# A change to a kernel

A Trainium2 kernel in raw Bass. Each change is traced through the code before it is run; then its result is given, and at the end why.

## The inputs

From the reference program:

~~~python
D_MODEL = 1024
BATCH = 1
SEQ = 512
DEPTH = 2
N_MIXERS = 2
N_A_LAYERS = (DEPTH + 1) // 2
N_B_LAYERS = DEPTH // 2
HG_EXPAND = 128
HG_HEADS = D_MODEL // HG_EXPAND
HG_KDIM = HG_EXPAND
HG_VDIM = D_MODEL // HG_HEADS
HG_CHUNK = 32
ATT_HEAD_DIM = 128
ATT_HEADS = D_MODEL // ATT_HEAD_DIM
DILATED_GROUPS = ((128, 1), (512, 4), (2048, 16))
N_GROUPS = len(DILATED_GROUPS)
ATT_QKV_COLS = N_GROUPS * 3 * ATT_HEADS * ATT_HEAD_DIM
ROPE_THETA = 500000.0
ROPE_DIM = ATT_HEAD_DIM // 4
D_FF = -(-(8 * D_MODEL) // (3 * 256)) * 256
NORM_EPS = 1e-6
ATT_HEADS_2 = 8
ATT_KV_HEADS = 2
ATT_HEAD_DIM_2 = 64
ATT_GROUP = ATT_HEADS_2 // ATT_KV_HEADS
WINDOW = 128
ATT_BLOCK = 128
ROPE_DIM_2 = ATT_HEAD_DIM_2 // 4
M_HEADS = 4
M_QK_DIM = 64
M_V_DIM = 128
M_CHUNK = 64
D_FF_2 = 4 * D_MODEL
EPS = 1e-6
ATT_Q_W = ATT_HEADS_2 * ATT_HEAD_DIM_2
ATT_KV_W = ATT_KV_HEADS * ATT_HEAD_DIM_2
M_QK_W = M_HEADS * M_QK_DIM
M_V_W = M_HEADS * M_V_DIM
D_IN = sum(IN_WIDTHS)
def setup_inputs(seed=0):
    out = dict(first_inputs(seed))
    for name, value in second_inputs(seed + 1).items():
        if name != "x":
            out[name + "_2"] = value
    return out
def setup_inputs(seed=0):
    import zlib
    import numpy as np
    out = dict(_drawn_inputs(seed))
    spreads = {}
    factors = {'norm_mix_2': 6.487,
     'att_q_norm_2': 8.0,
     'att_k_norm_2': 8.0,
     'att_sinks_2': 34.363,
     'm_head_norm_2': 8.0,
     'norm_ffn_2': 3.713}
    for name, (base, spread) in spreads.items():
        noise = np.random.default_rng([zlib.crc32(name.encode()), seed]).standard_normal(out[name].shape)
        drawn = base * np.exp(spread * noise) if base else spread * noise
        out[name] = jnp.asarray(drawn.astype(out[name].dtype))
    for name, factor in factors.items():
        out[name] = (out[name] * factor).astype(out[name].dtype)
    return out
~~~

## The kernel

This version passes the check below. Parts that the changes do not touch are left out, as marked.

~~~python
import concourse.bass as bass
import numpy as np
from concourse import mybir
from contextlib import ExitStack
F32 = mybir.dt.float32
F32R = mybir.dt.float32r
BF16 = mybir.dt.bfloat16
U16 = mybir.dt.uint16
I32 = mybir.dt.int32
ACT = mybir.ActivationFunctionType
ALU = mybir.AluOpType
AX = mybir.AxisListType.X
P = 128
S = 512
D = 1024
KT = D // P
TB = S // P
# ... lines 18 to 20 left out
ATT_HEADS, GROUPS = 8, 3
# ... lines 22 to 25 left out
SW_HEADS, SW_DIM = 8, 64
# ... lines 27 to 33 left out
def constants():
# ... lines 35 to 68 left out
    a_, r_ = np.arange(32), np.arange(4)
    tok = (4 * a_[None, :] + r_[:, None]).reshape(-1)
    qt, qa = tok[:, None], np.tile(a_, 4)[:, None]
    same4 = (qa - a_[None, :]) % 4 == 0
    dil = []
    for i in range(TB):
        keys = np.arange(-P if i else 0, P)[None, :]
        ok1 = np.concatenate([np.ones((P, 32 * i), bool), a_[None, :] <= qa], 1)
        ok2 = ok1 & np.tile(same4, (1, i + 1))
        dil += [n((keys <= qt) & (keys >= qt - P)), n(ok1), n(ok2)]
# ... lines 79 to 88 left out
    at, where = 0, {}
# ... lines 90 to 96 left out
    def take(self, sem, n=1):
        self.seen[sem] = self.seen.get(sem, 0) + n
        self.eng.wait_ge(sem, self.seen[sem])
# ... lines 100 to 103 left out
    def give(self, ins, sem, n=1):
        ins.then_inc(sem, n)
        self.given[sem] = self.given.get(sem, 0) + n
# ... lines 107 to 110 left out
def gemm_plan():
# ... lines 112 to 116 left out
    def ffn1(l):
        for half, n in enumerate(FF1_TILES):
# ... lines 119 to 123 left out
    add("at_v", 6, KT, "act")
# ... lines 125 to 140 left out
        g.update(c0=c, t0=t, inner0=inner, mine=freed[g["evictor"]], other=freed["dve" if g["evictor"] == "act" else "act"])
# ... lines 142 to 146 left out
def build(nc, a, out, where1, where2, where3, stop=None):
# ... lines 148 to 156 left out
    with ctx:
        hT = sb("hT", [P, KT, S])
        yT = sb("yT", [P, KT, S])
        with ExitStack() as room:
            junk, n_tokens = sb("squares_of_x", [P, TB, D], F32, room), sb("x_normed", [P, TB, D], F32, room)
# ... lines 162 to 180 left out
        with ExitStack() as room:
            hg_q, hg_f, hg_g = (sb(n, [P, 8, S], F32, room) for n in ("hg_q", "hg_f", "hg_g"))
            hg_v = sb("hg_v", [P, TB, D], F32, room)
# ... lines 184 to 188 left out
        with ExitStack() as room:
            at_v = sb("at_v", [P, TB, GROUPS * D], F32, room)
            at_qk = sb("at_qk", [P, 2, 2 * GROUPS, S], F32, room)
        with ExitStack() as room:
            gate = sb("gate", [P, 16, S], F32, room)
            with ExitStack() as sub:
# ... lines 195 to 197 left out
                with ExitStack() as sub2:
                    z_q = sb("z_q", [P, 4, S], F32, sub2)
                    z_v = sb("z_v", [P, TB, P], F32, sub2)
# ... lines 201 to 213 left out
        att_p, att_pt = [tmp[:, 0, :], tmp[:, 1, :]], [tmp[:, 2, :], tmp[:, 3, :]]
        att_o, att_rot = [tmp[:, 4, 0:P], tmp[:, 4, P:2 * P]], tmp[0:32, 5:7, :]
        win_p, win_pt = [tmp[:, 4, :], tmp[:, 5, :]], [tmp[:, 6, :], tmp[:, 7, :]]
# ... lines 217 to 221 left out
        X = ctx.enter_context(nc.psum_tensor("X", [P, 4, 512], F32))
# ... lines 223 to 245 left out
        hs = {k: sem("hgrn_" + k) for k in ("logs", "sums", "decays", "ready", "scores", "masked", "k_end", "k_end_transposed", "k_end_copied", "updates",
                                            "states", "output", "squares", "std", "normed", "transposed", "scaled", "done")}
        ms = {k: sem("mlstm_" + k) for k in ("softplus", "rows", "rows_exp", "rows_upper", "rows_split", "columns", "columns_copied", "k_transposed", "k_copied", "exponents", "weights_exp",
                                             "q_alone", "k_end", "scores", "decay", "weights", "q_decayed", "updates", "states",
                                             "output", "squares", "variance", "std", "normed", "transposed", "done")}
        ws = {k: sem("window_" + k) for k in ("q_squares", "k_squares", "q_sums", "k_sums", "q_std", "k_std", "q_scaled", "q_rotated", "k_rotated", "k_ready",
                                              "scores", "maximum", "weights", "normalized", "transposed", "copied", "output", "done", "sinks")}
        s_gate = sem("gates_ready")
        at = {k: sem("attention_" + k) for k in ("rotated", "scores", "maximum", "weights", "transposed", "copied",
                                                 "output", "scaled", "output_transposed", "done")}
        s_rope1, s_back, s_res, s_out = sem("first_rope_done"), sem("result_transposed"), sem("result_ready"), sem("result_written")
        c1 = lambda k: con1[:, where1[k][0]:where1[k][1]]
        ident, ones, halves, freq, sign, q8 = (c1(k) for k in ("ident", "ones", "half", "freq", "sign", "q8"))
        mk = lambda k, lo, hi: masks[:, where3[k][0] + lo:where3[k][0] + hi].bitcast(BF16)
        identb = mk("identb", 0, P)
        rhs_a, rows_b = tmp[:, 0, 0:P], tmp[:, 0, P:2 * P]
        flat = lambda t: t.rearrange("p a s -> p (a s)")
        x_view = flat(yT[:, :, :]).rearrange("p (b n) -> p b n", b=TB)
        Xf = flat(X[:, :, :])
        u_full = flat(n_tokens[:, :, :]).rearrange("p (k s) -> p k s", k=KT)
        out_view = X[:, 2:4, :].rearrange("p b (i c) -> p (b i) c", c=256)
        banks, banksf = (X, G), (Xf, flat(G[:, :, :]))
        LBC, HNG, MHN = 104, 112, 120
        NMIX, NFFN, QN, KN = 64, 80, 96, 98
        A1, C1, A2, C2 = 0, 8, 16, 24
        blk = lambda j: slice(j * P, (j + 1) * P)
        PASSES = ((0, 0), (0, 1), (1, 0))
        SUM_COLS = 96
        sums_of = lambda bank: bank[:, 0:TB * SUM_COLS].rearrange("p (j c) -> p j c", c=SUM_COLS)
        z_run = lambda *parts: [(sum(n for _, n in parts[:i]), first, n) for i, (first, n) in enumerate(parts)]
        Z_COLUMNS = (z_run((Z["q_a"], 512)), z_run((Z["k_a"], P), (Z["o_m"], P), (Z["q_m"], 256)), z_run((Z["k_m"], 512)),
                     z_run((Z["v_m"] + 256, 256), (Z["v_a"], P), (Z["if"], 2 * M_HEADS)), z_run((Z["o_m"] + P, 3 * P)))
        ATT_TILES, ATT_TICKS = ATT_HEADS * TB, 24
        def att_width(i):
            return (256 if i else P), 32 * (i + 1)
        def att_mask(i):
            lo = sum(sum(att_width(j)) + 32 * (j + 1) for j in range(i))
            return lo, lo + att_width(i)[0] + 64 * (i + 1)
        def att_start(t):
# ... lines 285 to 291 stand in the diff
        Z_TICKS, ZG_TICK, BR_TICK = 80, 40, 72
        WIN_UNITS = 2 * SW_HEADS
        def z_tick(T):
            if T < ZG_TICK:
                return "z", T // 8, T % 8 // 4, T % 4
            if T < BR_TICK:
                return "zg", (T - ZG_TICK) // 8, T % 8 // 4, T % 4
            return "br", (T - BR_TICK) // 4, 0, T % 4
        def z_ended(T):
            if not 8 <= T - 1 < Z_TICKS:
                return None
            kind, b, s, m = z_tick(T - 1)
            return (kind, b, m) if kind == "br" or s == 1 else None
        M_SPLIT = {BR_TICK + 3: (4, 5), BR_TICK + 7: (6,), Z_TICKS + 4: (7,)}
        def win_start(u):
            return 26 + 2 * u
        def win_at(T, after):
            return [u for u in range(WIN_UNITS) if win_start(u) + after == T]
        def head_start(h):
            return 62 + 4 * h
        def heads_at(T, after):
            return [h for h in range(M_HEADS) if head_start(h) + after == T]
        def keys_of(i):
            return (i - 1, i) if i else (0,)
        def m_bank(c):
            return (2, c // 2) if c % 2 else (c // 6, c // 2 % 3)
# ... lines 318 to 340 left out
        TAILS = {"hg_out": "ffn_in00", "ffn_out01": "at_v", "at_out": "ffn_in10", "ffn_out11": "z0",
                 "mo0": "ff_in00", "ff_out01": "z1", "mo1": "ff_in10"}
        HEADS = set(TAILS.values())
        half = [slice(0, 256), slice(256, 512)]
# ... lines 345 to 350 left out
        def summed_tile(name, b, m):
            if name in HEADS and b == 0 and name != "at_v":
# ... lines 353 to 385 left out
        def source(name, s, b, k0, k1):
            rows = lambda w: w.rearrange("(t p) n -> p t n", p=P)[:, k0:k1, :]
            one = lambda w, n=512, off=0: [(0, rows(w)[:, :, bass.ds(b * 512 + off, n)])]
            if name == "hg":
                kind, hf = HG[b]
                return [(0, rows(a["hgrn_w_in"][0])[:, :, bass.ds(D * "qfvg".index(kind) + 512 * hf, 512)])]
# ... lines 392 to 395 left out
            if name == "at_v":
                return [(0, rows(a["attn_w_in"][0])[:, :, (b // 2) * 3 * D + 2 * D + (b % 2) * 512:][:, :, 0:512])]
# ... lines 398 to 425 left out
        def _(sp):
# ... lines 427 to 441 left out
            for p, b in enumerate(FIRST_ADA):
# ... lines 443 to 455 left out
            for name in order:
                g = plan[name]
                if name == "at_v":
# ... lines 459 to 496 left out
        def _(act):
# ... lines 498 to 530 left out
            def norm_tail(name):
# ... lines 532 to 550 left out
                def deviation(hf, bank):
                    n.take(s_sqd)
                    j = slice(2 * hf, 2 * hf + 2)
                    n.give(sc.activation(rstd[:, 0, j], sums_of(X[:, bank, :])[:, j, 0], ACT.Sqrt, bias=EPS, scale=1.0 / D), s_std)
# ... lines 555 to 557 left out
                def sum_squares(hf, i):
# ... lines 559 to 562 left out
                    k = slice(4 + 2 * i, 6 + 2 * i)
# ... lines 564 to 571 left out
                def y_scale(k, cols):
                    n.give(sc.activation(yT[:, k, cols], yT[:, k, cols], ACT.Identity, scale=mix[:, c0 + 8 + k:c0 + 9 + k]), s_yout)
                def new_h_squares(hf, i):
# ... lines 575 to 578 left out
                    k = slice(4 + 2 * i, 6 + 2 * i)
# ... lines 580 to 620 left out
                else:
                    n.own(s_first)
                    sum_squares(0, 0)
                    y_scale(0, slice(0, 512))
                    y_scale(1, slice(0, 512))
                    sum_squares(0, 1)
                    y_scale(2, slice(0, 512))
                    deviation(0, 0)
                    y_scale(3, slice(0, 512))
# ... lines 630 to 676 left out
            n.give(sc.activation(rstd[:, 0, :], stat[:, 0:TB], ACT.Sqrt, bias=EPS, scale=1.0 / D), st["std"])
# ... lines 678 to 703 left out
            def hgrn(T):
                Dc, Di = (lambda h: hg_g[:, h % 4, :]), (lambda h: hg_g[:, 4 + h % 4, :])
                for hf in range(2):
                    four = slice(4 * hf, 4 * hf + 4)
# ... lines 708 to 730 left out
                for h in hg_at(T, 3):
                    n.take(hs["output"])
# ... lines 733 to 752 left out
                        hg_evict((T - 1) // 8, (T - 1) % 4)
                    hgrn(T)
                    if T < HG_TICKS and T % 4 == 2:
                        split("hg", T // 8, T % 8 // 4)
                    if T == 61:
                        act.wait_ge(s_inner, plan["hg"]["inner0"] + plan["hg"]["blocks"])
                        hg_upper(range(4))
                act.wait_ge(s_tile, plan["hg_out"]["t0"])
                hg_upper(range(4, KT))
            def hg_upper(ks):
                for k in ks:
                    n.take(hs["done"])
                    n.give(sc.copy(u_hi[:, k, :], hg_g[:, k, :]), s_uhi)
            def attention(T):
                for t in att_at(T, 2):
                    i, w0 = t % TB, att_width(t % TB)[0]
                    act.wait_ge(at["transposed"], t + 1)
                    nb, pt = w0 // P, att_pt[t % 2]
                    if i < TB - 1:
                        sc.copy(pt[:, 0:w0], X[:, 2, 0:w0])
                        ins = sc.copy(pt[0:32 * (i + 1), w0:w0 + 256], X[0:32 * (i + 1), 2, w0:w0 + 256])
                    else:
                        ins = sc.copy(pt, X[:, 2, :])
                    ins.then_inc(at["copied"], 1)
                for t in att_at(T, 1):
                    w = sum(att_width(t % TB)) + 32 * (t % TB + 1)
                    act.wait_ge(at["maximum"], t + 1)
# ... lines 780 to 786 stand in the diff
                        sc.copy(yT[:, h, :].rearrange("p (i a r) -> p i a r", i=TB, r=4), X[:, 3, :].rearrange("p (i r a) -> p i a r", i=TB, r=4)).then_inc(at["done"], 1)
                        n.made(at["done"], 1)
            def attention_tick(T):
                attention(T)
                p, tau = divmod(T - 1, ATT_TICKS)
                b, s, m = tau // 8, tau % 8 // 4, tau % 4
                if 0 <= p < 4 and s == 1:
                    g = plan[f"at_qk{p}"]
                    par, place = att_place(b, m)
                    if p:
                        act.wait_ge(at["scores"], 8 * p - 4 + 4 * par)
                    evicted(g, b, m, lambda: sc.copy(at_qk[:, par, place, :], G[:, m, :]))
                p, tau = divmod(T, ATT_TICKS)
                b, s, m = tau // 8, tau % 8 // 4, tau % 4
                if p < 4 and m == 2:
                    split(f"at_qk{p}", b, s)
                ks = {93: range(0, 4), 100: range(4, 6), 107: range(6, 7), att_last: range(7, 8)}.get(T, ())
                if T == 93:
                    act.wait_ge(s_inner, plan["at_qk3"]["inner0"] + plan["at_qk3"]["blocks"])
                elif T == 100:
                    act.wait_ge(s_tile, plan["at_out"]["t0"])
                for k in ks:
                    act.wait_ge(at["done"], k + 1)
                    n.own(at["done"])
                    n.give(sc.copy(u_hi[:, k, :], yT[:, k, :]), s_uhi)
            def window_keys(T, l):
                if T == 10:
                    act.wait_ge(s_free["act"], plan[f"z{l}"]["mine"] + 4)
                    n.give(sc.activation(tmp[:, 0:4, :], z_q[:, :, :], ACT.Square), ws["q_squares"])
                elif T in (12, 13):
                    i = 2 * (T - 12)
                    n.take(ws["q_sums"])
                    n.give(sc.activation(tmp[:, i:i + 2, :], X[:, i:i + 2, :], ACT.Sqrt, bias=EPS, scale=1.0 / SW_DIM), ws["q_std"])
                elif T == 14:
                    act.wait_ge(s_free["act"], plan[f"z{l}"]["mine"] + 5)
                    n.give(sc.activation(tmp[:, 4, :], z_k[:, 0, :], ACT.Square), ws["k_squares"])
                elif T == 16:
                    n.take(ws["k_sums"])
                    n.give(sc.activation(tmp[:, 4, :], X[:, 0, :], ACT.Sqrt, bias=EPS, scale=1.0 / SW_DIM), ws["k_std"])
                elif T == 24:
                    n.take(ws["k_rotated"])
                    n.take(ws["q_scaled"])
                    for kv in range(2):
                        for a_ in range(2):
                            ins = sc.copy(tmp[64 * a_:64 * a_ + 64, kv, :], z_k[64 * kv:64 * kv + 64, 0, :])
                    n.give(ins, ws["k_ready"])
            def window(T, l):
                for u in win_at(T, 4):
                    n.take(ws["transposed"])
                    w = 2 * P * len(keys_of(u % 4))
                    n.give(sc.copy(win_pt[u % 2][:, 0:w], X[:, 2, 0:w]), ws["copied"])
                for u in win_at(T, 1):
                    c = 12 * (u % 2)
                    n.take(ws["maximum"])
                    for a_ in range(2):
# ... lines 842 to 848 stand in the diff
            def m_gates(T):
                if T == 41:
                    act.wait_ge(s_free["act"], z_freed[0])
                    n.give(sc.activation(row[0], z_if[:, 1, :], ACT.Abs), s_act)
                    n.own(s_act)
                    n.give(sc.activation(row[0], row[0], ACT.Exp, scale=-1.0), s_act)
                    n.own(s_act)
                    n.give(sc.activation(row[0], row[0], ACT.Ln, bias=1.0), ms["softplus"])
                elif T == 51:
                    n.take(ms["rows"])
                    sc.copy(cosT[32:32 + M_HEADS, :], z_if[:, 0, :])
                    sc.activation(cosT[64:64 + M_HEADS, :], row[1], ACT.Exp)
                    sc.activation(cosT[96:96 + M_HEADS, :], row[3], ACT.Exp, scale=-1.0)
                    sc.activation(row[0], row[0], ACT.Exp)
                    n.give(sc.activation(srow[:, 6, :], srow[:, 5, :], ACT.Exp), ms["rows_exp"])
                elif T == 53:
                    sc.copy(sel_r[:, :], sel4[0:M_HEADS, :])
                    n.give(sc.copy(max_hi[:, :], row[2]), ms["rows_upper"])
                elif T == 58:
                    n.own(ms["rows_exp"])
                    n.give(sc.copy(decay_hi[:, :], row[0]), ms["rows_upper"])
            z_freed = [0]
            def gate_sigmoids(T, l):
                if T == 64:
                    act.wait_ge(s_free["act"], plan[f"zg{l}"]["mine"] + 8)
                    n.give(sc.activation(z_om[:, :, :], z_om[:, :, :], ACT.Sigmoid), s_gate)
# ... lines 875 to 881 left out
            def mlstm(T):
                for pr in range(2):
                    if T == 61 + pr:
                        n.take(ms["k_transposed"])
                        n.give(sc.copy(tmp[:, (4, 6)[pr], :], X[:, 1 + pr, :]), ms["k_copied"])
# ... lines 887 to 891 left out
                for h in heads_at(T, 5):
                    n.take(ms["output"])
# ... lines 894 to 898 left out
            def z_ticks(l):
                z_freed[0] = plan[f"z{l}"]["mine"] + 20
                for T in range(8, Z_TICKS):
# ... lines 902 to 906 left out
                    if T == BR_TICK - 3:
                        act.wait_ge(s_inner, plan[f"zg{l}"]["inner0"] + plan[f"zg{l}"]["blocks"])
                        act.wait_ge(ws["done"], n.given[ws["done"]])
# ... lines 910 to 922 left out
            def m_split(T):
                for k in M_SPLIT.get(T, ()):
                    n.take(ms["done"])
                    n.give(sc.copy(u_hi[:, k, :], yT[:, k, :]), s_uhi)
            def z_evict(l, kind, b, m):
# ... lines 928 to 939 left out
                elif b == 3:
                    evicted(g, b, m, lambda: sc.copy(z_vm[:, m, 2:4, 0:P], G[:, m, 0:256].rearrange("p (h d) -> p h d", h=2)),
                            lambda: sc.copy(z_v[:, m, :], G[:, m, 256:256 + P]),
# ... lines 943 to 949 left out
            for name in order:
# ... lines 951 to 967 left out
                elif name == "at_v":
                    linear(name, lambda g, b: [evicted(g, b, m, lambda: sc.copy(at_v[:, m, b * 512:b * 512 + 512], G[:, m, :])) for m in range(4)])
# ... lines 970 to 974 left out
                elif name.startswith("at_qk"):
                    p = int(name[-1])
                    for T in range(ATT_TICKS * p, ATT_TICKS * (p + 1) if p < 3 else att_last + 1):
# ... lines 978 to 1010 left out
        def _(dve):
# ... lines 1012 to 1093 left out
            def boundary(name):
# ... lines 1095 to 1119 left out
                def reciprocal(hf):
                    n.take(s_std)
                    j = slice(2 * hf, 2 * hf + 2)
                    n.give(v.reciprocal(rstd[:, 1, j], rstd[:, 0, j]), s_rstd)
                def scaled(hf, i):
# ... lines 1125 to 1130 left out
                    k = slice(4 * i, 4 * i + 4)
                    n.give(tt(yT[:, k, half[hf]], yT[:, k, half[hf]], wide(hf, 4), ALU.mult), s_dve)
                def added(hf, k0, k1):
                    n.own(s_dve)
                    k = slice(k0, k1)
                    n.give(tt(hT[:, k, half[hf]], hT[:, k, half[hf]], yT[:, k, half[hf]], ALU.add), s_h)
                def y_summed(hf, i):
                    k = slice(4 + 2 * i, 6 + 2 * i)
# ... lines 1139 to 1147 left out
                def added_sum(hf, i):
                    k = slice(4 + 2 * i, 6 + 2 * i)
# ... lines 1150 to 1364 left out
            def hg_gated(h):
                n.take(hs["scaled"])
                dve.wait_ge(s_free["act"], hg_landed("g", h))
                n.give(tt(hg_g[:, h, :], hg_q[:, h, :], hg_g[:, h, :], ALU.mult), hs["done"])
# ... lines 1369 to 1371 left out
            def hg_ticks():
                for T in range(HG_TICKS):
# ... lines 1374 to 1377 left out
                    elif T == 62:
                        n.own(hs["done"])
# ... lines 1380 to 1389 left out
                n.own(hs["done"])
# ... lines 1391 to 1393 left out
                n.own(hs["done"])
                hg_lower(7)
            def rope_tables():
                n.take(s_con, 48)
                two_pi = 2 * np.pi
                c_a = float(np.float32(6.28125))
                c_b = float((np.array([two_pi - c_a], np.float32).view(np.uint32) & np.uint32(0xFFFFF000)).view(np.float32)[0])
                c_c = float(np.float32(two_pi - c_a - c_b))
                magic = float(1.5 * 2 ** 23)
                link(v.tensor_copy(tmp[:, 0, :], sinT[:, :].bitcast(I32)))
                link(ts(tmp[:, 0, :], tmp[:, 0, :], freq, None, ALU.mult))
                link(ts(tmp[:, 1, :], tmp[:, 0, :], float(1 / two_pi), magic, ALU.mult, ALU.add))
                link(ts(tmp[:, 1, :], tmp[:, 1, :], -magic, None, ALU.add))
                for c in (c_a, c_b, c_c):
                    link(stt(tmp[:, 0, :], tmp[:, 1, :], -c, tmp[:, 0, :], ALU.mult, ALU.add))
                n.give(ts(tmp[:, 2, :], tmp[:, 0, :], 3.1415925, -3.1415925, ALU.min, ALU.max), d2a)
                n.take(a2d)
                link(ts(sinT[:, :], sinT[:, :], sign, None, ALU.mult))
                n.take(a2d)
            def rope(x, rot, mask, parts, tiles):
                wide = lambda t: t[0:parts, :].unsqueeze(1).broadcast_to([parts, tiles, S])
                link(v.stream_shuffle(rot, x, mask))
                tt(rot, rot, wide(sinT), ALU.mult)
                link(tt(x, x, wide(cosT), ALU.mult))
                return tt(x, x, rot, ALU.add)
            def attention(T):
                for t in att_at(T, 0):
                    w = sum(att_width(t % TB)) + 32 * (t % TB + 1)
                    c = 4 * (t % 2)
# ... lines 1423 to 1429 stand in the diff
                    ts(att_o[t % 2], X[:, t % 2, 0:P], stat[:, c + 3:c + 4], None, ALU.mult).then_inc(at["scaled"], 1)
            def rotation(p, b, j, part):
                swap = [(i + 16) % 32 for i in range(32)]
                par, place = att_place(b, 2 * j)
                x = at_qk[0:32, par, place:place + 2, :]
                wide = lambda t: t[0:32, :].unsqueeze(1).broadcast_to([32, 2, S])
                if part == 0:
                    dve.wait_ge(s_free["act"], plan[f"at_qk{p}"]["mine"] + 4 * b + 2 * j + 2)
                    if n.given.get(at["rotated"]):
                        n.own(at["rotated"])
                    link(v.stream_shuffle(att_rot, x, swap))
                    tt(att_rot, att_rot, wide(sinT), ALU.mult)
                else:
                    link(tt(x, x, wide(cosT), ALU.mult))
                    n.give(tt(x, x, att_rot, ALU.add), at["rotated"])
            def attention_tick(T):
                attention(T)
                for j in range(2):
                    for part in range(2):
                        p, tau = divmod(T - 7 - 2 * j - part, ATT_TICKS)
                        if 0 <= p < 4 and tau % 8 == 0:
                            rotation(p, tau // 8, j, part)
                            if (p, tau // 8, j, part) == (3, 2, 1, 1):
                                v.sem_inc(s_rope1, 1)
                p, tau = divmod(T, ATT_TICKS)
                if p < 4 and tau % 4 == 3:
                    split(f"at_qk{p}", tau // 8, tau % 8 // 4)
                ks = {93: range(0, 4), 100: range(4, 6), 107: range(6, 7), att_last: range(7, 8)}.get(T, ())
# ... lines 1458 to 1487 left out
            def window(T, l):
                for u in win_at(T, 2):
# ... lines 1490 to 1494 left out
                for u in win_at(T, 0):
# ... lines 1496 to 1550 left out
            def k_end(h):
                pr = h // 2
                for j in range(TB):
                    ins = ts(tmp[:, 3, blk(j)], z_km[:, j, pr * P:(pr + 1) * P], mcol[:, 16 + 4 * j + h:17 + 4 * j + h], None, ALU.mult)
                n.give(ins, ms["k_end"])
            def mlstm(T, l):
# ... lines 1557 to 1595 left out
                for h in heads_at(T, 7):
# ... lines 1597 to 1599 left out
                    n.give(stt(yT[:, 4 + h, :], X[:, 3, :], cols_a[:, MHN + 4 * l + h:MHN + 4 * l + h + 1], z_om[:, h, :],
                               ALU.mult, ALU.mult), ms["done"])
# ... lines 1602 to 1623 left out
            def m_split(T):
                for k in M_SPLIT.get(T, ()):
                    n.own(ms["done"])
# ... lines 1627 to 1641 left out
            for name in order:
# ... lines 1643 to 1673 left out
                elif name == "at_v":
                    linear(name, nothing)
                    rope_tables()
                elif name.startswith("at_qk"):
                    p = int(name[-1])
                    for T in range(ATT_TICKS * p, ATT_TICKS * (p + 1) if p < 3 else att_last + 1):
# ... lines 1680 to 1719 left out
        def _(pe):
            n = Counts(pe)
            mm, tr = nc.tensor.matmul, nc.tensor.transpose
# ... lines 1723 to 1741 left out
            def plain(name, b, x_hi, x_lo, tiles, x0, chunks, ms=range(4), tick=None):
                g = plan[name]
                for s in chunks:
# ... lines 1745 to 1748 left out
                    for m in ms:
# ... lines 1750 to 1765 left out
                        for part in (spec if isinstance(spec, list) else [None]):
                            for k in range(nk):
# ... lines 1768 to 1771 left out
                                for iw, ix in PASSES:
                                    first = kk == 0 and (iw, ix) == (0, 0) and (part is None or part is spec[0])
                                    last = kk == last_k and (iw, ix) == (1, 0)
                                    if part is None:
                                        c0, c1_ = spec or (m * P, m * P + P)
                                        ins = mm(G[0:c1_ - c0, m, :], w[iw][:, k, c0:c1_], xs[ix][:, x0(b) + kk, :],
                                                 start=first, stop=last, skip_group_check=True)
                                    else:
                                        tok, (c0, c1_), (o0, o1) = part
                                        ins = mm(G[:, m, o0:o1], tokens(xs[ix][:, kk, :], tok), w[iw][:, k, c0:c1_],
                                                 start=first, stop=last, skip_group_check=True)
# ... lines 1783 to 1786 left out
            def last_k_apart(name, b, x_hi, x_lo, x0, tick):
# ... lines 1788 to 1791 left out
                def step(m, k):
                    if m == 0:
                        pe.wait_ge(split_done, base + x0(b) + k + 1)
                    for iw, ix in PASSES:
                        ins = mm(G[:, m, :], w[iw][:, k, blk(m)], xs[ix][:, x0(b) + k, :], start=(k, iw, ix) == (0, 0, 0), stop=(k, iw, ix) == (3, 1, 0),
                                 skip_group_check=True)
# ... lines 1798 to 1807 left out
            def half_step(name, hf, s, m, k, b, x_hi, x_lo):
                g, slot, kk = plan[name], slot_of(name, b, s), 4 * s + k
                w, xs = (w_hi[slot], w_lo[slot]), (x_hi, x_lo)
                for iw, ix in PASSES:
                    ins = mm(half_tile(hf, m), w[iw][:, k, m * P:m * P + P], xs[ix][:, kk, half[hf]],
                             start=m % 2 == 0 and kk == 0 and (iw, ix) == (0, 0), stop=kk == g["ktiles"] - 1 and (iw, ix) == (1, 0),
                             skip_group_check=True)
# ... lines 1815 to 1871 left out
            def column_sums(bank, sq, js, start):
                for j in js:
                    ins = mm(X[:, bank, SUM_COLS * j:SUM_COLS * j + SUM_COLS], sq[:, blk(j)], ones[:, 0:SUM_COLS], start=start and j == 0, stop=True,
                             skip_group_check=True)
# ... lines 1876 to 1901 left out
            def spread(hf):
                n.take(s_rstd)
                for j in range(2 * hf, 2 * hf + 2):
                    ins = mm(X[:, 1 + 2 * hf, blk(j)], rstd[:, 1, j:j + 1].broadcast_to([P, P]), ident, start=True, stop=True, skip_group_check=True)
                n.give(ins, s_spread)
            def head(name, x_hi, x_lo, tiles):
# ... lines 1908 to 1912 left out
                for hf in range(2):
# ... lines 1914 to 1916 left out
                    for s in range(2):
# ... lines 1918 to 1927 left out
                        for k, ms in steps:
                            kk = 4 * s + k
                            pe.wait_ge(s_u, base + 8 * hf + kk + 1)
                            for m in ms:
                                if by_token:
                                    for iw, ix in PASSES:
                                        ins = mm(G[:, m, :], xs[ix][:, kk, blk(m)], w[iw][:, k, :], start=kk == 0 and (iw, ix) == (0, 0),
                                                 stop=kk == 7 and (iw, ix) == (1, 0), skip_group_check=True)
# ... lines 1936 to 1941 left out
                            done = ms[-1] == tiles_of[-1]
                            if hf and kk == 3 and done:
# ... lines 1944 to 1951 left out
                            elif kind == "d":
# ... lines 1953 to 1957 left out
                                elif kk == 5 and done:
                                    second_h_sums()
                                elif kk == 6 and not done:
# ... lines 1961 to 1963 left out
                            elif kk == 5 and done:
                                second_h_sums()
                            elif kk == 6 and not done:
                                spread(1)
            before = {b: plan[a_]["mine"] + 8 for a_, b in TAILS.items()}
            kind_before = {b: "s" if residual(a_) is None else "f" if a_.startswith("ffn_out") else "d" for a_, b in TAILS.items()}
            def ada_sum(i):
# ... lines 1971 to 1973 left out
                for q in range(4):
                    ins = mm(X[:, 3, SUM_COLS * q:SUM_COLS * q + SUM_COLS], accs[:, i % 2, blk(q)], ones[:, 0:SUM_COLS], start=True, stop=True,
                             skip_group_check=True)
# ... lines 1977 to 1985 left out
            def first_direct(p):
                pe.wait_ge(s_ada_first[p][0], 16)
                for q in range(4):
                    for k in range(ON_PE[p]):
                        mm(X[:, FIRST_SUMS[p], q:q + 1], first_raw[p][:, 0, k, blk(q)], cond[:, k:k + 1], start=q == k == 0, stop=False, skip_group_check=True)
            def first_sum(p):
                pe.wait_ge(s_astep, 8 * p + 8)
                for q in range(4):
                    ins = mm(X[:, FIRST_SUMS[p], q:q + 1], first_acc(p)[:, blk(q)], ones[:, 0:1], start=p not in ON_PE and q == 0, stop=True, skip_group_check=True)
                ins.then_inc(s_asum, 1)
            def first_block(x_hi, x_lo):
                def step(s, m, k):
                    w, xs = (w_hi[s], w_lo[s]), (x_hi, x_lo)
                    for iw, ix in PASSES:
                        ins = mm(G[:, m, :], w[iw][:, k, blk(m)], xs[ix][:, 4 * s + k, :], start=(s, k, iw, ix) == (0, 0, 0, 0),
                                 stop=(s, k, iw, ix) == (1, 3, 1, 0), skip_group_check=True)
# ... lines 2002 to 2051 left out
            def hgrn(T):
# ... lines 2053 to 2055 left out
                for h in hg_at(T, 0):
                    n.take(hs["ready"])
                    for j in range(TB):
                        ins = mm(X[:, 2, blk(j)], hg_f[:, h, blk(j)], hg_q[:, h, blk(j)], start=True, stop=True, skip_group_check=True)
# ... lines 2060 to 2063 left out
                for h in hg_at(T, 1):
                    n.take(hs["k_end_copied"])
                    n.take(hs["masked"])
                    if h:
                        pe.wait_ge(hs["normed"], h)
                    back = sum(hg_back(e) < T for e in range(HG_HEADS))
                    if back:
                        pe.wait_ge(hs["scaled"], back)
                    if h % 4 == 0:
                        pe.wait_ge(s_free["act"], hg_landed("v", h + 3))
                    for c in range(15):
                        r = slice(32 * (c % 4), 32 * (c % 4) + 32)
                        ins = mm(X[:, c % 4, blk(c // 4)], tmp[r, 1, blk(c // 4)], hg_v[r, c // 4, blk(h)],
                                 start=True, stop=True, skip_group_check=True)
                    n.give(ins, hs["updates"])
                for h in hg_at(T, 3):
                    n.take(hs["states"])
                    for j in range(TB):
                        mm(X[:, 0, blk(j)], tmp[:, 2 + h % 2, blk(j)], hg_v[:, j, blk(h)], start=j == 0, stop=False, skip_group_check=True)
                    for c in range(1, 16):
                        r = slice(32 * (c % 4), 32 * (c % 4) + 32)
                        ins = mm(X[r, 0, blk(c // 4)], hg_q[:, h, 32 * c:32 * c + 32], hg_state[:, c, :],
                                 start=False, stop=c == 15, skip_group_check=True, tile_position=(0, 32 * (c % 4)))
                    n.give(ins, hs["output"])
                for h in [h for h in range(HG_HEADS) if hg_back(h) == T]:
                    n.take(hs["normed"])
                    transposes(X[:, 1, :], lambda j: tmp[:, 5, blk(j)], TB, hs["transposed"])
# ... lines 2091 to 2097 stand in the diff
                        pe.wait_ge(at["done"], h)
                    ins = tr(X[:, 3, blk(i)], att_o[t % 2], ident)
                    if i == TB - 1:
                        ins.then_inc(at["output_transposed"], 1)
                for t in att_at(T, 0):
                    h, i = divmod(t, TB)
                    w0, w1 = att_width(i)
                    lo, hi = att_mask(i)
                    if i == 0:
                        pe.wait_ge(at["rotated"], 3 * h + 3)
                    if t >= 2:
                        pe.wait_ge(at["scaled"], t - 1)
                    q, k = (lambda g: at_qk[:, h % 2, 2 * g, :]), (lambda g: at_qk[:, h % 2, 2 * g + 1, :])
                    Sx = X[:, t % 2, :]
                    mm(Sx[:, 0:hi - lo], identb, mk("dil", lo, hi), start=True, stop=False, skip_group_check=True)
                    for g in range(GROUPS):
                        c0, c1_ = (w0 + w1 * (g - 1), w0 + w1 * g) if g else (0, w0)
                        for r in range(4):
                            keys = k(g)[:, r:P * i + P:4] if g else k(0)[:, P * i + P - w0:P * i + P]
# ... lines 2117 to 2122 stand in the diff
                    nb = w0 // P
                    pe.wait_ge(at["weights"], t + 1)
                    if t:
                        pe.wait_ge(at["copied"], t)
                    for j in range(nb):
                        tr(X[:, 2, blk(j)], att_p[t % 2][:, blk(j)], ident)
                    for g in (1, 2):
# ... lines 2130 to 2148 stand in the diff
                    if T in OUT_TICKS:
                        if T == OUT_TICKS[0]:
                            pe.wait_ge(s_free["act"], plan["at_out"]["other"])
                        plain("at_out", 0, u_hi, u_lo, None, lambda b: 0, range(1), ms=(OUT_TICKS.index(T),))
            def window_keys(T):
                if T in (11, 12):
                    if T == 11:
                        n.take(ws["q_squares"])
                    for t in range(2 * (T - 11), 2 * (T - 11) + 2):
                        ins = mm(X[:, t, :], halves, tmp[:, t, :], start=True, stop=True)
                    n.give(ins, ws["q_sums"])
                elif T == 15:
                    n.take(ws["k_squares"])
# ... lines 2162 to 2179 stand in the diff
                    if u == 0:
                        n.take(ws["k_ready"])
                        n.take(ws["q_rotated"], 2)
                    else:
                        n.take(ws["weights"])
                    for a_ in range(2):
                        mm(X[:, a_, 0:256], identb, mk("sw", 256 if i else 0, 512 if i else 256), start=True, stop=False, skip_group_check=True)
                    for a_ in range(2):
                        r = slice(64 * a_, 64 * a_ + 64)
# ... lines 2189 to 2197 stand in the diff
            def gate_columns(T):
                if T != 59:
                    return
                n.take(ms["rows_exp"])
                n.take(ws["weights"])
                for j in range(TB):
                    mm(X[:, 0, 68 * j:68 * j + 68], cosT[:, blk(j)], ident[:, 32:100], start=j == 0, stop=True, skip_group_check=True)
                for h in range(M_HEADS):
                    ins = mm(X[:, 0, 272 + 8 * h:280 + 8 * h], sel4[0:4, blk(h)], srow[:, 6, :], start=False, stop=True, skip_group_check=True)
                n.give(ins, ms["columns"])
            def mlstm(T):
                for pr in range(2):
                    if T == 60 + pr:
                        transposes(X[:, 1 + pr, :], lambda j: z_km[:, j, pr * P:(pr + 1) * P], TB, ms["k_transposed"])
                for h in heads_at(T, 6):
                    n.take(ms["normed"])
                    transposes(X[:, 3, :], lambda j: yT[:, 4 + h, blk(j)], TB, ms["transposed"])
                for h in heads_at(T, 4):
                    n.take(ms["states"])
                    n.take(ms["done"] if h else ws["done"])
                    W, qs = tmp[:, (0, 5)[h % 2], :], tmp[:, (2, 7)[h % 2], :]
                    for j in range(TB):
                        mm(out_view[:, j, 0:P + 1], W[:, blk(j)], z_vm[:, j, h, :], start=j % 2 == 0, stop=False, skip_group_check=True)
                    for c in range(1, 8):
                        r = slice(64 * (c % 2), 64 * (c % 2) + 64)
                        ins = mm(out_view[r, c // 2, 0:P + 1], qs[:, 64 * c:64 * c + 64], m_state[:, c - 1, :],
                                 start=False, stop=c == 7, skip_group_check=True)
                    n.give(ins, ms["output"])
                for h in heads_at(T, 0):
                    pr, sel = h // 2, sel_r[:, blk(h)]
                    if h == 0:
                        n.take(ms["columns_copied"])
                        n.take(ms["k_copied"])
                    mm(X[:, 0, :], identb, mk("ml", 0, 512), start=True, stop=False)
                    if h == 0:
                        n.take(ms["rows_split"])
                    mm(X[:, 0, :], sel, max_hi[:, :], start=False, stop=False)
                    n.give(mm(X[:, 0, :], sel, max_lo[:, :], start=False, stop=True), ms["exponents"])
                    n.take(ms["q_alone"])
                    for j in range(TB):
                        ins = mm(X[:, 1, blk(j)], tmp[:, (4, 6)[pr], blk(j)], tmp[:, 1, blk(j)], start=True, stop=True, skip_group_check=True)
                    n.give(ins, ms["scores"])
                for h in heads_at(T, 1):
# ... lines 2241 to 2243 left out
                    mm(X[:, 0, :], sel_r[:, blk(h)], decay_hi[:, :], start=True, stop=False)
                    n.give(mm(X[:, 0, :], sel_r[:, blk(h)], decay_lo[:, :], start=False, stop=True), ms["decay"])
                for h in heads_at(T, 2):
# ... lines 2247 to 2251 left out
                    for c in range(7):
                        r = slice(64 * (c % 2), 64 * (c % 2) + 64)
                        bank, i = m_bank(c)
                        ins = mm(X[:, bank, (P + 1) * i:(P + 1) * (i + 1)], tmp[r, 3, blk(c // 2)], z_vm[r, c // 2, h, :],
                                 start=True, stop=True, skip_group_check=True)
# ... lines 2257 to 2270 left out
            def value_tiles(b, m):
                return [(m if b < 2 else slice(m, S, 4), (0, 512), (0, 512))]
# ... lines 2273 to 2293 left out
            for name in order:
# ... lines 2295 to 2311 left out
                elif name == "at_v":
# ... lines 2313 to 2326 left out
                elif name.startswith("br"):
                    u_ready()
                    linear(name, u_hi, u_lo, x0=lambda b: 0 if b < 2 else 4, tick=lambda t: z_steps(BR_TICK + t) if t <= 8 else None)
                    n.take(ms["done"])
# ... lines 2331 to 2348 left out
def make(nc, inputs, stop=None):
# ... lines 2350 to 2354 left out
    arrays.update(in_con1=con1, in_con2=con2, in_masks=masks)
# ... lines 2356 to 2358 left out
    out = nc.dram_tensor("out", (1, S, D), F32, kind="ExternalOutput").ap()
# ... lines 2360 to 2368 left out
~~~

## The check

Each version is built for the chip and then run in the instruction-level simulator with its race detector on. The run must end, and the outputs must be finite and agree with the reference within bounds. A version can fail by a data race, a semaphore race, a deadlock, NaN or inf, wrong values, a read of memory that it has not written, or a refusal by the build. The simulator fills memory that was never written with NaN and refuses most reads of bytes that still belong to an earlier tile.

## Change 1, to the kernel above

~~~diff
--- before.py
+++ after.py
@@ -285,7 +285,7 @@
             return 18 + 12 * (t // TB) + 3 * (t % TB)
         def att_at(T, after):
             return [t for t in range(ATT_TILES) if att_start(t) + after == T]
-        att_last = att_start(ATT_TILES - 1) + 8
+        att_last = att_start(ATT_TILES - 1) + 7
         def att_place(b, m):
             tile_ = 4 * b + m
             return tile_ // 6, tile_ % 6
@@ -780,7 +780,7 @@
                     c = 4 * (t % 2)
                     sc.activation(att_p[t % 2][:, 0:w], X[:, t % 2, 0:w], ACT.Exp, bias=stat[:, c + 1:c + 2], scale=ATT_SCALE,
                                   accum_out=stat[:, c + 2:c + 3]).then_inc(at["weights"], 1)
-                for t in att_at(T, 7):
+                for t in att_at(T, 6):
                     if t % TB == TB - 1:
                         h = t // TB
                         act.wait_ge(at["output_transposed"], h + 1)
@@ -842,7 +842,7 @@
                         sc.activation(win_p[u % 2][:, 256 * a_:256 * a_ + 256], X[:, a_, 0:256], ACT.Exp,
                                       bias=stat[:, c + 2 + a_:c + 3 + a_], scale=SW_DIM ** -0.5, accum_out=stat[:, c + 4 + a_:c + 5 + a_])
                     n.give(sc.activation(stat[:, c + 6:c + 8], stat[:, c + 6:c + 8], ACT.Exp), ws["weights"])
-                for u in win_at(T, 6):
+                for u in win_at(T, 7):
                     if u % 4 == 3:
                         n.take(ws["output"])
                         n.give(sc.copy(yT[:, u // 4, :], X[:, 3, :]), ws["done"])
@@ -1423,7 +1423,7 @@
                     dve.wait_ge(at["scores"], t + 1)
                     link(v.tensor_reduce(stat[:, c:c + 1], X[:, t % 2, 0:w], AX, ALU.max))
                     ts(stat[:, c + 1:c + 2], stat[:, c:c + 1], -ATT_SCALE, None, ALU.mult).then_inc(at["maximum"], 1)
-                for t in att_at(T, 5):
+                for t in att_at(T, 4):
                     c = 4 * (t % 2)
                     dve.wait_ge(at["output"], t + 1)
                     link(v.reciprocal(stat[:, c + 3:c + 4], stat[:, c + 2:c + 3]))
@@ -2091,7 +2091,7 @@
             def hg_tiles(b, m):
                 return [(m, (0, 512), (0, 512))] if HG[b][0] == "v" else None
             def attention(T):
-                for t in att_at(T, 6):
+                for t in att_at(T, 5):
                     h, i = divmod(t, TB)
                     pe.wait_ge(at["scaled"], t + 1)
                     if i == 0 and h:
@@ -2117,6 +2117,19 @@
                             ins = mm(Sx[32 * r:32 * r + 32, c0:c1_], q(g)[:, P * i + r:P * i + P:4], keys,
                                      start=False, stop=True, skip_group_check=True, tile_position=(0, 32 * r))
                     ins.then_inc(at["scores"], 1)
+                for t in att_at(T, 3):
+                    h, i = divmod(t, TB)
+                    w0, w1 = att_width(i)
+                    nb, pt, o = w0 // P, att_pt[t % 2], X[:, t % 2, 0:P]
+                    cols = lambda g: slice(g * D + h * P, g * D + (h + 1) * P)
+                    pe.wait_ge(at["copied"], t + 1)
+                    for g in (1, 2):
+                        for r in range(4):
+                            mm(X[32 * r:32 * r + 32, t % 2, 0:P], pt[0:w1, P * (nb + g - 1) + 32 * r:P * (nb + g - 1) + 32 * r + 32],
+                               at_v[0:w1, r, cols(g)], start=g == 1, stop=False, skip_group_check=True, tile_position=(0, 32 * r))
+                    for j in range(nb):
+                        ins = mm(o, pt[:, blk(j)], at_v[:, i - nb + 1 + j, cols(0)], start=False, stop=j == nb - 1, skip_group_check=True)
+                    ins.then_inc(at["output"], 1)
                 for t in att_at(T, 2):
                     i = t % TB
                     w0, w1 = att_width(i)
@@ -2130,19 +2143,6 @@
                         c = w0 + w1 * (g - 1)
                         ins = tr(X[0:w1, 2, blk(nb + g - 1)], att_p[t % 2][:, c:c + w1], ident)
                     ins.then_inc(at["transposed"], 1)
-                for t in att_at(T, 4):
-                    h, i = divmod(t, TB)
-                    w0, w1 = att_width(i)
-                    nb, pt, o = w0 // P, att_pt[t % 2], X[:, t % 2, 0:P]
-                    cols = lambda g: slice(g * D + h * P, g * D + (h + 1) * P)
-                    pe.wait_ge(at["copied"], t + 1)
-                    for j in range(nb):
-                        mm(o, pt[:, blk(j)], at_v[:, i - nb + 1 + j, cols(0)], start=j == 0, stop=False, skip_group_check=True)
-                    for g in (1, 2):
-                        for r in range(4):
-                            ins = mm(X[32 * r:32 * r + 32, t % 2, 0:P], pt[0:w1, P * (nb + g - 1) + 32 * r:P * (nb + g - 1) + 32 * r + 32],
-                                     at_v[0:w1, r, cols(g)], start=False, stop=g == 2, skip_group_check=True, tile_position=(0, 32 * r))
-                    ins.then_inc(at["output"], 1)
             def attention_tail():
                 for T in range(4 * ATT_TICKS, att_last):
                     attention(T)
@@ -2162,18 +2162,6 @@
                     n.take(ws["q_std"], 2)
                     n.give(mm(X[:, 0, :], halves, tmp[:, 4, :], start=True, stop=True), ws["k_sums"])
             def window(T):
-                for u in win_at(T, 5):
-                    t, i = divmod(u, 4)
-                    kv, keys = t // 2, keys_of(i)
-                    n.take(ws["copied"])
-                    if i == 0 and u:
-                        n.take(ws["done"])
-                    for j, kb in enumerate(keys):
-                        for a_ in range(2):
-                            ins = mm(X[64 * a_:64 * a_ + 64, 3, blk(i)], z_v[:, kb, 64 * kv:64 * kv + 64], win_pt[u % 2][:, blk(a_ * len(keys) + j)],
-                                     start=i == 0, stop=kb == i, skip_group_check=True, tile_position=(0, 64 * a_))
-                    if i == 3:
-                        n.give(ins, ws["output"])
                 for u in win_at(T, 0):
                     t, i = divmod(u, 4)
                     kv, lo = t // 2, (i - 1) * P if i else 0
@@ -2189,9 +2177,24 @@
                         ins = mm(X[:, a_, 0 if i else P:256], z_q[r, t, blk(i)], tmp[r, kv, lo:(i + 1) * P],
                                  start=False, stop=True, skip_group_check=True)
                     n.give(ins, ws["scores"])
+                for u in win_at(T, 6):
+                    t, i = divmod(u, 4)
+                    kv, keys = t // 2, keys_of(i)
+                    if u == WIN_UNITS - 1:
+                        n.take(ws["copied"])
+                    if i == 0 and u:
+                        n.take(ws["done"])
+                    for j, kb in enumerate(keys):
+                        for a_ in range(2):
+                            ins = mm(X[64 * a_:64 * a_ + 64, 3, blk(i)], z_v[:, kb, 64 * kv:64 * kv + 64], win_pt[u % 2][:, blk(a_ * len(keys) + j)],
+                                     start=i == 0, stop=kb == i, skip_group_check=True, tile_position=(0, 64 * a_))
+                    if i == 3:
+                        n.give(ins, ws["output"])
                 for u in win_at(T, 3):
                     cur = (0, 1) if u % 4 else (1,)
                     n.take(ws["normalized"])
+                    if u:
+                        n.take(ws["copied"])
                     for j, c in enumerate([2 * a_ + k for a_ in range(2) for k in cur]):
                         ins = tr(X[:, 2, blk(j)], win_p[u % 2][:, blk(c)], ident)
                     n.give(ins, ws["transposed"])
~~~

### Trace

1. The hunks in order.
   - `att_last`: `att_start(31)+8` becomes `+7`, a loop bound.
   - ACT attention: the `at["done"]` copy (X bank 3 to `yT`) moves from offset 7 to 6.
   - ACT window: the `ws["done"]` copy (X bank 3 to `yT`) moves from 6 to 7.
   - DVE attention: reciprocal and scaling (`stat`, `att_o`, X banks 0/1) move from 5 to 4.
   - PE attention: transposes of `att_o` into X bank 3 move from 6 to 5.
   - PE attention: the weights-times-value block moves from offset 4 to 3, now after the scores and before the transposes; groups 1 and 2 go first, group 0 last, with changed `start`/`stop`.
   - PE window: the value block moves from 5 to 6, after the scores. Its `n.take(ws["copied"])` is kept only for u=15, and the transposes at offset 3 take `ws["copied"]` if u>0.

2. Attention ticks. `att_start(t)` is 18+12h+3i = 18+3t. Score t+1 shares a tick with value t (offset 3), and transposes t+1 share one with output transposes t. The chain is now exp 1, transposes 2, copy 2, value 3, scaling 4, output transposes 5, done 6. Each later consumer is one tick behind its producer. For t=0: value at tick 21, scaling 22, transposes 23. For t=31: 114, 115, 116, and done at 117.

3. Do the loop bounds still cover it? `att_last` is 111+7 = 118. ACT runs to 118, including done at 117, and its `ks` at 118 wait `done` 8. PE's tail runs 96 to 117 and needs 116. The earlier `ks` hold: done 4 at 69 against 93, done 6 at 93 against 100, done 7 at 105 against 107. The value of `OUT_TICKS` is in lines left out; whether it names tick 118 cannot be settled.

4. Does the reordered accumulation still add up? Group 1 writes `X[32*r:32*r+32, t % 2, 0:P]` with `start=g == 1`, once for each quadrant r. The Trainium skill's PSUM page says such a start clears the bits of the bank on only the quadrants written, so r=1 leaves r=0's bits set. Group 2 and the 128-partition group 0 matmuls then accumulate on columns 0 to 127, where every quadrant has its bits set. Old score columns beyond 128 are not read. The sum is unchanged apart from order.

5. Can value t overwrite scores still being read? Transposes t waited `at["weights"]` t+1, so exp t has read the bank. Score t+2 reuses the bank after `at["scaled"]` t+1; scaling t is at 18+3t+4, two ticks earlier than that score. `att_pt[t % 2]` is rewritten by copy t+2, which waits `transposed` t+3, an increment issued after value t; the TensorE page says matmuls complete in program order. This closes.

6. `att_o[t % 2]`: scaling t waits `output` t+1, and PE issues value t at 18+3t+3, after output transposes t-2 at 18+3t-1. Bank 3: transposes for i=0 wait `done` h; done for unit 4h-1 is at start(4h)+3, against start(4h)+5. `stat` column c+2 is rewritten by exp t+2 only after `maximum` t+3, behind score t+2, which waited scaling t. No attention fault among the printed lines.

7. Window ticks: unit u starts at 26+2u. Scores are at +0, exp +1, normalization +2, transposes +3, copy +4, value +6, done +7. Scores u and value u-3 share an even tick; transposes have odd ticks.

8. Counts of `ws["copied"]`: ACT gives 16 per layer. PE takes 15 in the transposes (u=1 to 15) and one in value 15, so 16, and `seen` stays in step for the second layer. Value u at 32+2u follows transposes u+1 at 31+2u, which took copy u. Thus value 0 at tick 32 has seen 1, value 7 at 46 has seen 8, and value 15 at 62 takes the sixteenth itself. The data of every value block is covered.

9. Reuse of `win_pt[u % 2]`: copy u+2 (ACT tick 34+2u) takes `transposed` u+3, given after value u at 32+2u. Closed. `ws["done"]`: takes are at u=4, 8, 12 and in head 0 at tick 66; done for u=3 is at ACT tick 39 against value 4 at 40, and done for u=15 at 63 against 66. No cycle.

10. X bank 2 between window units: transposes u take copy u-1 before writing. That replaces the wait which the old value block u-1 made earlier in the same tick, 29+2u. Closed for u=1 to 15.

11. Who writes X bank 2 after unit 15? The last window transposes are at 26+30+3 = 59 and the ACT copy at tick 60: `sc.copy(win_pt[u % 2][:, 0:w], X[:, 2, 0:w])`, with w=512. Next comes PE `mlstm`: `if T == 60 + pr: transposes(X[:, 1 + pr, :], ...)`. With pr=1 that is tick 61, writing X bank 2. Is copy 15 known to be done by then?

12. Before the change, value 15 was at 26+30+5 = 61 and took `ws["copied"]` number 16. That is the wait which can guard this write, if `window` is called ahead of `mlstm` in a tick; the call order is in lines left out. After the change the sixteenth take is at tick 62. At tick 59 the transposes take only number 15, for copy 14.

13. Does some other PE wait stand between? `gate_columns` at 59 takes `ms["rows_exp"]` (ACT tick 51) and `ws["weights"]` number 16 (exp 15, ACT tick 57); both precede copy 15. The `mlstm` transposes at 60 and 61 print no take. `ms["k_copied"]` is taken at 62, by head 0. `ws["done"]` number 4 is taken at 66.

14. Projection waits: ticks 60 and 61 are `zg` b=2, s=1, m=0 and 1. Waits for the weight split are in left-out lines. Eviction of these tiles begins at ACT tick 61, and the G banks are reused only from tick 64. Nothing printed makes PE wait for ACT's copy 15.

15. So after PE finishes transposes 15 it may go on through ticks 60 and 61 and write X bank 2, while ACT is started by the same `transposed` increment to read 512 columns of that bank. They share bytes on all quadrants with no edge between them. The PSUM page also makes a TensorE write with a ScalarE read in one bank and quadrant a collision.

16. The neighbouring places: X bank 1 at tick 60 is covered by `ws["weights"]` at 59. `tmp[:, 6, :]`, written by ACT at 62, was read by value 14 at PE tick 60, ahead of the second `k_transposed`. `tmp[:, 7, :]`, read by value 15 at 62, is next used by head 1, later. Bank 3 waits for `ws["done"]`.

17. Weighing: attention closes except for the unseen `OUT_TICKS`. The window counts balance, but the last `copied` take now comes one tick after the mLSTM transposes rewrite X bank 2. A happens-before race detector should report that on any schedule, unless a hidden wait orders it. The forecast is a data race between PE's k transposes and ACT's copy of unit 15.

Verdict before the run: it fails with a data race (chance of passing: 14 in 100).

### Result

The version failed with a data race.

~~~text
PsumBankConflict: PSUM bank conflict (core 0): PE WRITE(X) and the earlier Activation READ(X) both use PSUM bank 6, partitions 0-31, and nothing orders them: the earlier instruction is Activation instruction #892 and engine PE is only synchronized with Activation instructions through #889.
Prior Instruction I-2627 : ACT TensorCopy wait:S[window_transposed]>=16 out=[dt.float32@tmp_set+3584:[[4096, 128], [1, 512]]] in=[dt.float32@X_set+1024:[[2048, 128], [1, 512]]]  update:S[window_copied]++1
Current Instruction I-18757 :  PE Matmult out=[dt.float32@X_set+1024:[[2048, 128], [1, 128]]] in=[dt.float32@con1_set:[[388, 128], [1, 128]], dt.float32@z_km_set+128:[[1024, 128], [1, 128]]] start_tensor_calc=True stop_tensor_calc=True is_transpose=True tile_size=(128, 128) tile_position=(0, 0) 
~~~

## Trying a fix

Step 15 found it. `window_transposed` at 16 marks ACT's unit-15 copy out of X bank 2, and `z_km_set+128` marks the `pr` = 1 transposes at tick 61. The sixteenth `ws["copied"]` take must precede those transposes; moved there, it still precedes value 15 at tick 62.

~~~diff
--- before.py
+++ after.py
@@ -2181,6 +2181,4 @@
                     t, i = divmod(u, 4)
                     kv, keys = t // 2, keys_of(i)
-                    if u == WIN_UNITS - 1:
-                        n.take(ws["copied"])
                     if i == 0 and u:
                         n.take(ws["done"])
@@ -2212,4 +2210,6 @@
                 for pr in range(2):
                     if T == 60 + pr:
+                        if pr:
+                            n.take(ws["copied"])
                         transposes(X[:, 1 + pr, :], lambda j: z_km[:, j, pr * P:(pr + 1) * P], TB, ms["k_transposed"])
                 for h in heads_at(T, 6):
~~~

At tick 61 PE now waits for copy 15 before it rewrites bank 2, and value 15 follows in PE's order. Takes stay at 15 plus one per layer, so the second layer's counts hold. Copy 15 needs only transposes issued at tick 59, so no cycle is visible. What remains is the unseen `OUT_TICKS` and left-out readers of the shifted window output; a pass is likely. Chance of passing: 85 in 100.

The patched version passed the check.

The run confirms that the moved take orders the bank 2 write after copy 15; the patched version was not run on a chip. No hunk was run alone, so none is proven by itself. "needs only transposes issued at tick 59" leaves out ACT's earlier queued work. The patch cures the fault. A take at `pr` = 0 should order the pair too, one tick earlier than needed, but that was not run.

## Why change 1 failed

A quadrant of a PSUM bank may be rewritten only after its last reader on another engine is known to have finished. Before the change, the take in value block 15 gave PE that knowledge in the tick of the transposes. That it came ahead of them is inferred from the pass of the starting version, since the call order of `window` and `mlstm` is in lines left out.

The Trainium skill's PSUM page says that a TensorE write and a ScalarE read in one bank and quadrant at once raise `PSUM_COLLISION` and can return wrong data, so a run on a chip in which the two overlap can go wrong.

The trace in hindsight. The forecast was right, by the true cause. Steps 11 to 13 decided it, and they hold.



Steps 3, 12 and 14 touched left-out lines (`OUT_TICKS`, the call order of `window` and `mlstm`, the split waits). The failing run settles that no hidden wait covers the pair. The patched version's pass settles for the simulator that the attention reordering of steps 2 to 6 holds.

To carry over. When a block that carries a semaphore take is moved later on its engine's queue, list every instruction that now comes ahead of the take on that queue and relied on it, including other phases that write the same PSUM bank, and not only the block's own operands.
